# A change to a kernel

A Trainium2 kernel in Tile. Each change is traced through the code before it is run; then its result is given, and at the end why.

## The inputs

From the reference program:

~~~python
D_MODEL = 2048
BATCH = 1
SEQ = 256
DEPTH = 2
CHUNK = 64
Q_BLOCK = 128
NORM_EPS = 1e-6
A_HEADS = 8
A_HEAD_DIM = 128
IDX_HEADS = 16
IDX_DIM = 64
TOPK_MAX = 256
POOL_WINDOWS = (2, 4, 8, 16)
POOL_GROUP = 256
POOL_WIDTH = POOL_GROUP * len(POOL_WINDOWS)
C_HEADS = 8
Q_LORA = 512
KV_LORA = 256
QK_NOPE = 128
QK_ROPE = 64
V_HEAD = 128
ROPE_THETA = 10000.0
LRU_WIDTH = 1024
LRU_BLOCKS = 8
LRU_CONV = 4
LRU_C = 8.0
D_FF = 4096
FFN_CONV = 3
A_WIDTH = A_HEADS * A_HEAD_DIM
AB_IN = 3 * A_WIDTH + IDX_HEADS * IDX_DIM + IDX_DIM + IDX_HEADS + POOL_WIDTH
AB_OUT = A_WIDTH + POOL_WIDTH
CD_IN = Q_LORA + KV_LORA + QK_ROPE + 2 * LRU_WIDTH
CD_OUT = C_HEADS * V_HEAD + LRU_WIDTH
N_EVEN = (DEPTH + 1) // 2
N_ODD = DEPTH // 2
kernel_name = 'hybrid_dsa_pool_mla_rglru_convffn'
~~~

The reference program's inputs, by name, type and shape:

~~~text
x: float32 [1, 256, 2048]
positions: int32 [1, 256]
mix_pre_g: float32 [2, 2048]
mix_post_g: float32 [2, 2048]
ffn_pre_g: float32 [2, 2048]
ffn_post_g: float32 [2, 2048]
ffn_up: float32 [2, 2048, 8192]
ffn_conv_w: float32 [2, 3, 8192]
ffn_conv_b: float32 [2, 8192]
ffn_down: float32 [2, 4096, 2048]
ab_w_in: float32 [1, 2048, 5200]
pool_w: float32 [1, 4, 256, 256]
pool_b: float32 [1, 4, 256]
pool_scale: float32 [1, 1024]
ab_w_out: float32 [1, 2048, 2048]
cd_w_in: float32 [1, 2048, 2880]
q_norm_g: float32 [1, 512]
w_q_up: float32 [1, 512, 1536]
kv_norm_g: float32 [1, 256]
w_kv_up: float32 [1, 256, 2048]
lru_conv_w: float32 [1, 4, 1024]
lru_conv_b: float32 [1, 1024]
lru_wa: float32 [1, 8, 128, 128]
lru_ba: float32 [1, 1024]
lru_wx: float32 [1, 8, 128, 128]
lru_bx: float32 [1, 1024]
lru_lambda: float32 [1, 1024]
cd_w_out: float32 [1, 2048, 2048]
~~~

## The kernel

This version passes the check below. Parts that the changes do not touch are left out, as marked.

~~~python
import math
from contextlib import ExitStack
import concourse.bass as bass
import concourse.tile as tile
from concourse import mybir
from concourse.masks import make_identity
from concourse._compat import with_exitstack
F32 = mybir.dt.float32
F32R = mybir.dt.float32r
I32 = mybir.dt.int32
AF = mybir.ActivationFunctionType
ALU = mybir.AluOpType
AX = mybir.AxisListType
P = 128
T = 256
D = 2048
KD = D // P
DFF = 4096
EPS = 1e-6
NEG = -1e30
RAWS = 4
PIECES = 5
HP = 400
LP = 500
KEEP_WARM = 4
WARM = 8
HOLD = 3
ROOT = 15
EARLY = 6
SINGLE = 2
LRU_EARLY = 4
AHEAD = 4
BEF = 3
_VECS = [
# ... lines 35 to 39 left out
_COL = {}
# ... lines 41 to 46 left out
NPK = _n + 17
@with_exitstack
def trunk(ctx: ExitStack, tc: tile.TileContext, a: dict, out: bass.AP):
    nc = tc.nc
    cpool = ctx.enter_context(tc.tile_pool(name="cpool", bufs=1))
    hpool = ctx.enter_context(tc.tile_pool(name="hpool", bufs=1))
    wpool = ctx.enter_context(tc.tile_pool(name="wpool", bufs=RAWS))
    spool = ctx.enter_context(tc.tile_pool(name="spool", bufs=1))
    psum = ctx.enter_context(tc.tile_pool(name="psum", bufs=8, space=bass.MemoryType.PSUM))
    cnt = [0]
    def nm(s):
        cnt[0] += 1
        return f"{s}_{cnt[0]}"
    def w1(shape=None, dt=F32):
        return spool.tile(shape or [P, T], dt, tag="w1", name=nm("w1"), bufs=5)
    def w2(shape):
        return spool.tile(shape, F32, tag="w2", name=nm("w2"), bufs=7)
    def acc_bank(shape):
        return psum.tile(shape, F32, tag="ps", name=nm("acc"))
    def ms_bank(shape):
        return psum.tile(shape, F32, tag="ps", name=nm("ms"))
    xT = cpool.tile([P, KD, T], F32, tag="xT", name="xT")
    pk = cpool.tile([P, NPK], F32, tag="pk", name="pk")
    ident = cpool.tile([P, P], F32, tag="ident", name="ident")
    ones = cpool.tile([P, P], F32, tag="ones", name="ones")
    nc.gpsimd.memset(ones, 1.0)
    one1 = cpool.tile([1, 2], F32, tag="one1", name="one1")
    nc.gpsimd.memset(one1, 1.0)
    eps_c = cpool.tile([P, 3], F32, tag="eps", name="eps_c")
# ... lines 76 to 78 left out
    def load_table(after=None):
        def go():
            nc.scalar.activation(eps_c[:, 1:2], eps_c[:, 0:1], AF.Abs_reciprocal_sqrt)
        if after is None:
            go()
        else:
            with tc.issue_after(after.ins):
                go()
    def col(name, vec, i):
        c0, w = _COL[name]
        return pk[:, c0 + vec * w + i:c0 + vec * w + i + 1]
    jobs = []
    state = {"piece": 0, "take": 0, "count": 0, "seq": 0, "hold": 0, "after": (), "stop": 1 << 30}
    def plan(tag, src, cw, ks, n, single=0):
        k0 = 0
        while k0 < ks:
            m = min(n, ks - k0) if k0 >= single else 1
            jobs.append({"tag": tag, "src": src, "k0": k0, "n": m, "cw": cw, "raw": None})
            k0 += m
    def plan2(tag0, src0, tag1, src1, cw, ks, n, single=0):
        i = len(jobs)
        plan(tag0, src0, cw, ks, n, single)
        plan(tag1, src1, cw, ks, n, single)
        m = (len(jobs) - i) // 2
        jobs[i:] = [jobs[i + x % 2 * m + x // 2] for x in range(2 * m)]
    def load_x(k0, k1):
        nc.sync.dma_start(xT[:, k0:k1, :], a["xT"][:, k0:k1, :])
    def emit_dma(j):
        if j["raw"] is None:
            if "x" in j:
                load_x(*j["x"])
            t = wpool.tile([P, j["n"], j["cw"]], F32, tag="wr", name=nm("wr"), bufs=RAWS)
            src = j["src"][j["k0"] * P:(j["k0"] + j["n"]) * P, :]
            nc.sync.dma_start(t, src.rearrange("(k p) c -> p k c", p=P))
            j["raw"] = t
    def emit_piece(j):
        emit_dma(j)
        hi = wpool.tile([P, j["n"], j["cw"]], F32R, tag="wh", name=nm("wh"), bufs=PIECES)
        lo = wpool.tile([P, j["n"], j["cw"]], F32R, tag="wl", name=nm("wl"), bufs=PIECES)
        with ExitStack() as es:
            if state["hold"]:
                for i in state["after"]:
                    es.enter_context(tc.issue_after(i.ins))
                state["hold"] -= 1
            state["act"] = nc.scalar.copy(hi, j["raw"])
            state["dve"] = nc.vector.tensor_tensor(lo, j["raw"], hi.bitcast(F32), op=ALU.subtract)
        j["hi"], j["lo"] = hi, lo
    def behind_pieces(fn):
        with tc.issue_after(state["act"].ins), tc.issue_after(state["dve"].ins):
            return fn()
    def ahead(upto):
        while state["piece"] < min(upto, len(jobs), state["stop"]):
            emit_piece(jobs[state["piece"]])
            state["piece"] += 1
        for j in jobs[state["piece"]:state["piece"] + RAWS - 1]:
            emit_dma(j)
    def take(tag):
        i = state["take"]
        state["take"] += 1
        ahead(i + PIECES - 1)
        j = jobs[i]
        assert j["tag"] == tag, (j["tag"], tag)
        return j["hi"], j["lo"], j["k0"], j["n"]
    queue = []
    def later(pieces, fn):
        state["seq"] += 1
        queue.append((state["count"] + pieces, state["seq"], fn))
    def between(mm):
        state["count"] += 1
        while True:
            due = sorted(q for q in queue if q[0] <= state["count"])
            if not due:
                return
            queue.remove(due[0])
            with tc.issue_after(mm.ins):
                due[0][2]()
    def flush():
        while queue:
            q = min(queue)
            queue.remove(q)
            q[2]()
    F4 = [P] * 4
    WIDE = [(0,), (1,), (2,), (3,)]
    def three(ps, wh, wl, x, k, start, stop):
        nc.tensor.matmul(ps, wh, x.hi(k), start=start, stop=False, skip_group_check=True)
        nc.tensor.matmul(ps, wl, x.hi(k), start=False, stop=False, skip_group_check=True)
        return nc.tensor.matmul(ps, wh, x.lo(k), start=False, stop=stop, skip_group_check=True)
    def product(banks, layout, widths, pieces, x, ks, korder, before_last=None):
        nb = len(layout)
        last = pieces[-1][2] + pieces[-1][3] == ks
        tiles = [(hi, lo, kk, k0 + kk) for hi, lo, k0, n in pieces for kk in range(n)]
        if last:
            groups = [[(t, b) for t in tiles] for b in range(nb)]
        else:
            groups = [[(t, b) for t in tiles for b in range(nb)]]
        for group in groups:
            apart = [(*t, b, slice(P * layout[b][0], P * layout[b][0] + P)) for t, b in group if type(layout[b]) is tuple]
            for hi, lo, kk, i, b, c in apart:
                mm = nc.tensor.matmul(banks[b], hi[:, kk, c], x.both(korder[i] if korder else i), start=i == 0, stop=False,
                                      skip_group_check=True)
            for hi, lo, kk, i, b, c in apart:
                mm = nc.tensor.matmul(banks[b][:, 0, :], lo[:, kk, c], x.hi(korder[i] if korder else i), start=False,
                                      stop=i == ks - 1, skip_group_check=True)
            for (hi, lo, kk, i), b in group:
                if type(layout[b]) is tuple:
                    continue
                if last and before_last is not None and b == nb - 1 and i == tiles[-2][3]:
                    before_last(banks)
                k = korder[i] if korder else i
                for j, m in enumerate(layout[b]):
                    c = slice(P * m, P * m + widths[m])
                    mm = three(banks[b][:widths[m], j, :], hi[:, kk, c], lo[:, kk, c], x, k,
                               i == 0 and j == 0, i == ks - 1 and j == len(layout[b]) - 1)
        for _ in pieces:
            between(mm)
    def chunk(tag, x, ks, widths, korder=None, layout=None, before_last=None):
        n = len(widths)
        if layout is None:
            layout = [list(range(i, min(i + 2, n))) for i in range(0, n, 2)]
        banks = [acc_bank([P, 2, T]) for _ in layout]
        done = 0
        while done < ks:
            pieces = [take(tag)]
            if before_last is not None and done + 2 * pieces[0][3] == ks:
                pieces.append(take(tag))
            product(banks, layout, widths, pieces, x, ks, korder, before_last)
            done += sum(x[3] for x in pieces)
        return banks
    def chunk2(tag0, tag1, x, ks):
        banks = [[make([P, 2, T]) for _ in range(2)] for make in (acc_bank, ms_bank)]
        done = 0
        while done < ks:
            for tag, bk in zip((tag0, tag1), banks):
                piece = take(tag)
                if done == 0:
                    hi, lo, _, n = piece
                    for w, xx in ((hi, x.hi), (lo, x.hi), (hi, x.lo)):
                        for m in range(4):
                            mm = nc.tensor.matmul(bk[m // 2][:, m % 2, :], w[:, 0, P * m:P * m + P], xx(0),
                                             start=w is hi and xx == x.hi and m % 2 == 0, stop=False, skip_group_check=True)
                    if n == 1:
                        between(mm)
                        continue
                    piece = (hi[:, 1:n, :], lo[:, 1:n, :], 1, n - 1)
                product(bk, [[0, 1], [2, 3]], F4, [piece], x, ks, None)
            done = piece[2] + piece[3]
        return banks
    def merge(dst, bank):
        t = w1()
        nc.scalar.copy(t, bank[:, 1, :])
        nc.vector.tensor_tensor(dst, bank[:, 0, :], t, op=ALU.add)
    def tok_chunk(tag, x, ks, cw):
        banks = [acc_bank([P, cw]) for _ in range(2)]
        done = 0
        while done < ks:
            hi, lo, k0, n = take(tag)
            last = done + n == ks
            if last:
                order = [(k, b) for b in range(2) for k in range(n)]
            else:
                order = [(k, b) for k in range(n) for b in range(2)]
            for kk, b in order:
                k = k0 + kk
                xhk, xlk = x.hi(k)[:, b * P:(b + 1) * P], x.lo(k)[:, b * P:(b + 1) * P]
                nc.tensor.matmul(banks[b], xhk, hi[:, kk, :], start=done + kk == 0, stop=False)
                nc.tensor.matmul(banks[b], xhk, lo[:, kk, :], start=False, stop=False)
                mm = nc.tensor.matmul(banks[b], xlk, hi[:, kk, :], start=False, stop=done + kk == ks - 1)
            done += n
            between(mm)
        return banks
    def H(i, dt=F32):
        return hpool.tile([P, 8, T], dt, tag=f"H{i}", name=nm(f"H{i}"))
    def big(idx, dt=F32):
        return [H(i, dt) for i in idx]
    class Halves:
        def __init__(self, idx):
            self.t = [hpool.tile([P, 4, 2, T], F32R, tag=f"H{i}", name=nm(f"H{i}")) for i in idx]
        def hi(self, k):
            return self.t[k // 4][:, k % 4, 0, :]
        def lo(self, k):
            return self.t[k // 4][:, k % 4, 1, :]
        def both(self, k):
            return self.t[k // 4][:, k % 4, :, :]
        def __add__(self, other):
            r = Halves(())
            r.t = self.t + other.t
            return r
    def at(b):
        def f(k, n=None):
            t = b[k // 8]
            return t[:, k % 8, :] if n is None else t[:, k % 8:k % 8 + n, :]
        return f
    def split(src, hi, lo):
        i = nc.scalar.copy(hi, src)
        nc.vector.tensor_tensor(lo, src, hi.bitcast(F32), op=ALU.subtract)
        return i
    def bc(r, n=2):
        return r[:, None, :].to_broadcast([P, n, T])
    def root(ps, n, tag, with_table=None, with_step=None):
        r = spool.tile([P, T], F32, tag=f"r_{tag}", name=nm("rstd"))
        t = w1()
        i = nc.scalar.activation(r, ps, AF.Abs_reciprocal_sqrt, bias=eps_c[:, 0:1], scale=1.0 / n)
        early = with_table(r, i) if with_table else None
        nc.vector.scalar_tensor_tensor(t, r, -0.5 / n, r, op0=ALU.mult, op1=ALU.mult)
        nc.vector.scalar_tensor_tensor(t, ps, n * EPS, t, op0=ALU.add, op1=ALU.mult)
        if with_step:
            with_step(t, early)
        nc.vector.scalar_tensor_tensor(r, t, 1.5, r, op0=ALU.add, op1=ALU.mult)
        return r
    def rstd_from(parts, n, tag):
        ps = ms_bank([P, T])
        for i, s in enumerate(parts):
            nc.tensor.matmul(ps, ones, s, start=i == 0, stop=i == len(parts) - 1)
        return root(ps, n, tag)
    def columns(r, scale=1.0):
        c = spool.tile([P, 2], F32, tag="rcol", name=nm("rcol"), bufs=2)
        ps = ms_bank([P, 2])
        for i in range(2):
            nc.tensor.matmul(ps[:, i:i + 1], r[0:1, i * P:(i + 1) * P], one1[:, 0:1], start=True, stop=True)
        nc.vector.tensor_scalar(c, ps, scale, None, op0=ALU.mult)
        return c
    def x_squares():
        s = spool.tile([P, 2, T], F32, tag="s_pre", name=nm("sq"))
        for k in range(0, KD, 2):
            if k == 0:
                nc.scalar.activation(s, xT[:, 0:2, :], AF.Square)
            else:
                t = w2([P, 2, T])
                nc.scalar.activation(t, xT[:, k:k + 2, :], AF.Square)
                nc.vector.tensor_tensor(s, s, t, op=ALU.add)
        return [s[:, 0, :], s[:, 1, :]]
    def pre(gname, layer, k, x):
        g = col(gname, layer, k)
        i = nc.scalar.activation(x.hi(k), xT[:, k, :], AF.Copy, scale=g)
        return i, nc.vector.scalar_tensor_tensor(x.lo(k), xT[:, k, :], g, x.hi(k).bitcast(F32), op0=ALU.mult, op1=ALU.subtract)
    def squares(parts, k0, st):
        for i, ps in enumerate(parts):
            k = k0 + i
            t = st["s"] if k == 0 else w1()
            sq = nc.scalar.activation(t, ps, AF.Square)
            if k >= KD - 2:
                st["tail"].append(t)
            elif k > 0:
                nc.vector.tensor_tensor(st["s"], st["s"], t, op=ALU.add)
        return sq
    def gained(parts, k0, gname, layer, mg):
        for i, ps in enumerate(parts):
            nc.scalar.activation(mg(k0 + i), ps, AF.Copy, scale=col(gname, layer, k0 + i))
    def residual(mg, st, gname, layer, x):
        wm = ms_bank([P, T])
        for _ in range(KEEP_WARM):
            nc.tensor.matmul(wm, ones, st["tail"][-1], start=True, stop=True)
        first = st["first"]
        def table(r, act):
            u, d = w1(), w1()
            nc.vector.tensor_tensor(u, first[:, 0, :], r, op=ALU.mult)
            nc.vector.tensor_tensor(x.hi(0), u, first[:, 1, :], op=ALU.add)
            nc.gpsimd.tensor_tensor(d, first[:, 1, :], x.hi(0).bitcast(F32), op=ALU.subtract)
            with tc.issue_after(act.ins):
                st["rest"]()
            return u, d
        def low(t, ud):
            u, d = ud
            nc.vector.scalar_tensor_tensor(u, t, 1.5, u, op0=ALU.add, op1=ALU.mult)
            st["low"] = nc.vector.tensor_tensor(x.lo(0), d, u, op=ALU.add)
        rs = root(st["ps"], D, "post", table, low)
        def step(k, n):
            xs = xT[:, k:k + n, :]
            t = w2([P, n, T])
            nc.vector.tensor_tensor(t, mg(k, n), bc(rs, n), op=ALU.mult)
            nc.vector.tensor_tensor(xs, xs, t, op=ALU.add)
            for i in range(max(k, 1), k + n):
                did = pre(gname, layer, i, x)
                if i == 1:
                    state.update(after=did, hold=HOLD, stop=1 << 30)
# ... lines 354 to 363 left out
    def last_sum(pref, layer, o, ks, gname, u, gb):
# ... lines 365 to 373 left out
        ss = spool.tile([P, 2, 4], F32, tag="sm", name="ss", bufs=4)
        pre_b = spool.tile([P, 2], F32, tag="rcol", name=nm("pre"), bufs=2)
        pre_n = spool.tile([P, 2], F32, tag="rcol", name=nm("pre"), bufs=2)
        rs = spool.tile([P, 2], F32, tag="rcs", name="rs")
        tn = spool.tile([P, 2], F32, tag="lz", name="tn")
        def part(c):
            return slice(512 * c, 512 * c + 512)
        def take_out(c, b, bank):
            nc.scalar.activation(w2([P, 512]), bank, AF.Square, accum_out=ss[:, b, c:c + 1])
            nc.vector.tensor_tensor(u[b][:, part(c)], bank, gb[:, part(c)], op=ALU.mult)
# ... lines 384 to 391 left out
        banks = [acc_bank([P, 512]) for _ in range(2)]
        def products(b, tiles):
            for hi, lo, kk, k in tiles:
                xh, xl = o.hi(k)[:, b * P:(b + 1) * P], o.lo(k)[:, b * P:(b + 1) * P]
                nc.tensor.matmul(banks[b], xh, hi[:, kk, :], start=k == 0, stop=False)
                nc.tensor.matmul(banks[b], xh, lo[:, kk, :], start=False, stop=False)
                mm = nc.tensor.matmul(banks[b], xl, hi[:, kk, :], start=False, stop=k == ks - 1)
            return mm
        def last_root(b):
            r, t, s = rs[:, b:b + 1], tn[:, b:b + 1], ss[:, b, 3:4]
            nc.scalar.activation(r, s, AF.Abs_reciprocal_sqrt, bias=pre_b[:, b:b + 1], scale=1.0 / D)
            nc.vector.scalar_tensor_tensor(t, r, -0.5 / D, r, op0=ALU.mult, op1=ALU.mult)
            nc.vector.scalar_tensor_tensor(t, s, pre_n[:, b:b + 1], t, op0=ALU.add, op1=ALU.mult)
            nc.vector.scalar_tensor_tensor(r, t, 1.5, r, op0=ALU.add, op1=ALU.mult)
        def scaled(b, c):
            v = u[b][:, part(c)]
            if c % 2:
                nc.scalar.activation(v, v, AF.Copy, scale=rs[:, b:b + 1])
            else:
                nc.vector.tensor_scalar(v, v, rs[:, b:b + 1], None, op0=ALU.mult)
        def back(b, c):
            pt = ms_bank([P, 4, P])
            for j in range(4):
                nc.tensor.transpose(pt[:, j, :], u[b][:, 512 * c + P * j:512 * c + P * j + P], ident)
            xs = xT[:, 4 * c:4 * c + 4, b * P:(b + 1) * P]
            nc.vector.tensor_tensor(xs, xs, pt, op=ALU.add)
            nc.sync.dma_start(out[:, 4 * c:4 * c + 4, b * P:(b + 1) * P], xs)
        done = 0
        while done < ks - AHEAD:
            hi, lo, k0, n = take(f"{pref}3")
            for kk in range(n):
                for b in range(2):
                    mm = products(b, [(hi, lo, kk, k0 + kk)])
            done += n
            between(mm)
        tiles = []
        while done < ks:
# ... lines 429 to 449 left out
    def head(score_mm, qscale, bias, v_of, oh_, ol_, gap=2, end=None):
        def scores():
            ps = ms_bank([P, 3 * P])
            score_mm(ps)
            s = w2([P, 3 * P])
            mx = spool.tile([P, 8], F32, tag="sm", name=nm("sm"), bufs=4)
            for i, sl in enumerate((S0, S1)):
                nc.vector.scalar_tensor_tensor(s[:, sl], ps[:, sl], qscale[:, i:i + 1], bias[:, sl], op0=ALU.mult, op1=ALU.add)
                nc.vector.tensor_reduce(mx[:, i:i + 1], s[:, sl], op=ALU.max, axis=AX.X, negate=True)
            for i, sl in enumerate((S0, S1)):
                nc.scalar.activation(s[:, sl], s[:, sl], AF.Exp, bias=mx[:, i:i + 1], accum_out=mx[:, 2 + i:3 + i])
            nc.vector.reciprocal(mx[:, 4:6], mx[:, 2:4])
            for i, sl in enumerate((S0, S1)):
                nc.scalar.activation(s[:, sl], s[:, sl], AF.Copy, scale=mx[:, 4 + i:5 + i])
            later(gap, lambda: transposes(s))
        def transposes(s):
            pt = ms_bank([P, 3 * P])
            for i in range(3):
                nc.tensor.transpose(pt[:, i * P:(i + 1) * P], s[:, i * P:(i + 1) * P], ident)
            pT = w2([P, 3 * P])
            nc.scalar.copy(pT, pt)
            later(2, lambda: values(pT))
        def values(pT):
            o = ms_bank([P, T])
            nc.tensor.matmul(o, v_of(0), pT[:, 0:T], start=True, stop=False, skip_group_check=True)
            nc.tensor.matmul(o[:, P:T], v_of(1), pT[:, T:], start=False, stop=True, skip_group_check=True)
            i = split(o, oh_, ol_)
            if end is not None:
                end(i)
        return scores
    ab, cd = a["ab_w_in"], a["cd_w_in"]
    AB_Q, AB_K, AB_V, AB_QI, AB_KI, AB_U = 0, 1024, 2048, 3072, 4096, 4176
# ... lines 482 to 486 left out
        def __init__(self, ap, order):
            self.ap, self.order = ap, order
        def __getitem__(self, key):
            k0 = self.order[key[0].start // P] * P
            return self.ap[k0:k0 + key[0].stop - key[0].start, :]
    for c in range(4):
        plan(f"abo{c}", a["ab_w_out"][:, 512 * c:512 * c + 512], 512, 16, 2)
    def plan_ffn(layer):
        up = a["ffn_up"][layer]
        for c in range(8):
            g, v = up[:, 512 * c:512 * c + 512], up[:, DFF + 512 * c:DFF + 512 * c + 512]
            if c == 0:
                plan2(f"g{layer}{c}", g, f"v{layer}{c}", v, 512, 16, 2)
            else:
                plan(f"g{layer}{c}", g, 512, 16, 2)
                plan(f"v{layer}{c}", v, 512, 16, 2)
        for c in range(4):
            plan(f"d{layer}{c}", a["ffn_down"][layer][:, 512 * c:512 * c + 512], 512, 32, 2)
    plan_ffn(0)
    plan2("xl0", cd[:, 832:1344], "xl1", cd[:, 1344:1856], 512, 16, 2)
    plan("cq", cd[:, 0:512], 512, 16, 2)
    plan("ckv", cd[:, 512:832], 320, 16, 2)
    for i in range(2):
        plan(f"qu{i}", a["w_q_up"][:, 768 * i:768 * i + 768], 768, 4, 1)
        for g in (2 * i, 2 * i + 1):
            plan(f"kv{g}", a["w_kv_up"][:, 512 * g:512 * g + 512], 512, 2, 2)
        plan(f"yg{i}", cd[:, 1856 + 512 * i:2368 + 512 * i], 512, 16, 2)
    CD_ORDER = [0, 1, 2, 3, 8, 9, 10, 11, 4, 5, 6, 7, 12, 13, 14, 15]
    for c in range(4):
        plan(f"cdo{c}", _Rows(a["cd_w_out"][:, 512 * c:512 * c + 512], CD_ORDER), 512, 16, 2)
    plan_ffn(1)
    emit_dma(jobs[0])
    nc.scalar.dma_start(pk[:, 0:KD], a["pk"][:, 0:KD])
    nc.scalar.dma_start(xT[:, 0:1, :], a["xT"][:, 0:1, :])
    load_table()
    emit_dma(jobs[1])
    load_x(1, 2)
    for k in range(2, KD, 2):
        jobs[k + 1]["x"] = (k, k + 2)
    for i in range(2, RAWS + 1):
        emit_dma(jobs[i])
    later(8, lambda: nc.sync.dma_start(pk[:, KD:], a["pk"][:, KD:]))
    wm = ms_bank([P, P])
    for _ in range(WARM):
        nc.tensor.matmul(wm, ones, ones, start=True, stop=True)
    make_identity(nc, ident)
    xg = Halves((0, 1, 2, 3))
    def first_pre(k):
        for i in (k, k + 1):
            pre("mix_pre_g", 0, i, xg)
    pre("mix_pre_g", 0, 0, xg)
    ahead(2)
    pre("mix_pre_g", 0, 1, xg)
    ahead(4)
    first_pre(2)
    for k in range(4, KD, 2):
        later(k - 3, lambda k=k: first_pre(k))
    R = {}
    def squared():
        R["sq"] = x_squares()
    def rooted():
        R["rp"] = rstd_from(R.pop("sq") if "sq" in R else x_squares(), D, "pre")
    def raw_evac(banks, dst, k):
        for b, bank in enumerate(banks):
            nc.scalar.copy(dst[:, k + 2 * b:k + 2 * b + 2, :], bank)
    qi = H(6)
    later(12, lambda: behind_pieces(squared))
    first, second = chunk2("qi0", "qi1", xg, 16)
    raw_evac(first + second, qi, 0)
    bki, = chunk("ki", xg, 16, [80])
    ki2 = spool.tile([P, T], F32, tag="krz0", name="ki2")
    wT = spool.tile([P, 2, 16], F32, tag="wT", name="wT")
    def keys():
        rooted()
        rp = R["rp"]
        nc.vector.tensor_tensor(ki2[0:64, :], bki[0:64, 0, :], rp[0:64, :], op=ALU.mult)
        nc.vector.tensor_tensor(ki2[64:P, :], bki[0:64, 0, :], rp[0:64, :], op=ALU.mult)
        wi = w1([16, T])
        nc.vector.tensor_tensor(wi, bki[64:80, 0, :], rp[64:80, :], op=ALU.mult)
        def weights():
            R["rcol"] = columns(rp)
            wps = ms_bank([P, 2, 16])
            for i in range(2):
                nc.tensor.transpose(wps[:, i, :], wi[:, i * P:(i + 1) * P], ident[0:16, 0:16])
            for i in range(2):
                nc.vector.tensor_scalar(wT[:, i, :], wps[:, i, :], R["rcol"][:, i:i + 1], 2.0 ** -5, op0=ALU.mult, op1=ALU.mult)
        later(2, weights)
    later(1, keys)
    score = spool.tile([P, 3 * P], F32, tag="score", name="score")
    def index_pair(h):
        banks = [ms_bank([P, 3 * P]) for _ in range(2)]
        for sl, qs, ks in ((S0, S0, S0), (S1, slice(P, T), slice(0, T))):
            for j, lg in enumerate(banks):
                pr = slice(64 * j, 64 * j + 64)
                nc.tensor.matmul(lg[:, sl], qi[pr, h // 2, qs], ki2[pr, ks], start=True, stop=True)
        for j, lg in enumerate(banks):
            rl = w2([P, 3 * P])
            nc.scalar.activation(rl, lg, AF.Relu)
            for i, sl in enumerate((S0, S1)):
                w = wT[:, i, h + j:h + j + 1]
                if h + j == 0:
                    nc.vector.tensor_scalar(score[:, sl], rl[:, sl], w, None, op0=ALU.mult)
                else:
                    nc.vector.scalar_tensor_tensor(score[:, sl], rl[:, sl], w, score[:, sl], op0=ALU.mult, op1=ALU.add)
    def select():
        nc.gpsimd.memset(score[0:64, 64:128], -3.0e38)
        nc.gpsimd.memset(score[0:64, P + 192:P + 256], -3.0e38)
        for sl in (S0, S1):
            for r in range(8):
                m8 = spool.tile([P, 8], F32, tag="m8", name=nm("m8"), bufs=2)
                nc.vector.max(m8, score[:, sl])
                nc.vector.match_replace(out=score[:, sl], in_to_replace=m8, in_values=score[:, sl], imm_value=-3.4e38)
        nc.vector.tensor_scalar(score, score, -3.39e38, NEG, op0=ALU.is_gt, op1=ALU.mult)
# ... lines 600 to 604 left out
    for i in range(2):
        for b, bank in enumerate(tok_chunk(f"ab{AB_V + 512 * i}", xg, 16, 512)):
            nc.scalar.activation(vv[:, b, 512 * i:512 * i + 512], bank, AF.Copy, scale=R["rcol"][:, b:b + 1])
    rcs = spool.tile([P, 2], F32, tag="rcs", name="rcs")
    nc.vector.tensor_scalar(rcs, R["rcol"], 128 ** -0.5, None, op0=ALU.mult)
    rp = R["rp"]
    q, kk_ = H(4), H(5)
    ao = Halves((8, 9, 10, 11))
    def dsa_scores(h):
        def f(ps):
            nc.tensor.matmul(ps[:, S0], q[:, h, 0:P], kk_[:, h, 0:P], start=True, stop=True)
            nc.tensor.matmul(ps[:, S1], q[:, h, P:T], kk_[:, h, :], start=True, stop=True)
        return f
    def dsa_head(h, end=None):
        return head(dsa_scores(h), rcs, score, lambda b: vv[:, b, P * h:P * h + P], ao.hi(h), ao.lo(h), end=end)
    for i in range(2):
        for m, bank in enumerate(chunk(f"ab{AB_Q + 512 * i}", xg, 16, F4, layout=WIDE)):
            merge(q[:, 4 * i + m, :], bank)
        for m, bank in enumerate(chunk(f"ab{AB_K + 512 * i}", xg, 16, F4, layout=WIDE)):
            merge(kk_[:, 4 * i + m, :], bank)
            if m % 2:
                kp = kk_[:, 4 * i + m - 1:4 * i + m + 1, :]
                nc.vector.tensor_tensor(kp, kp, bc(rp), op=ALU.mult)
        for h in range(4 * i, 4 * i + 4):
            later(2 + 3 * (h % 4), dsa_head(h, load_table if h == 7 else None))
    pw = H(6)
    nc.gpsimd.dma_start(pw, a["pool_w"].rearrange("(k p) d -> p k d", p=P))
    rc0 = _COL["rcount"][0]
    PAD = 16
    def pool_group(g, banks):
# ... lines 635 to 637 left out
        for j in range(2):
            merge(u[:, j, PAD:], banks[j])
        nc.vector.tensor_tensor(u[:, :, PAD:], u[:, :, PAD:], bc(rp), op=ALU.mult)
        s, lo_ = u, 0
        for j in range(g + 1):
# ... lines 643 to 651 left out
        nc.vector.tensor_tensor(pl[:, :, 0:win - 1], pl[:, :, 0:win - 1], u[:, :, PAD:PAD + win - 1], op=ALU.subtract)
        def product():
            for m in range(2):
                o = ms_bank([P, T])
                for k in range(2):
                    nc.tensor.matmul(o, pw[:, 2 * g + k, m * P:(m + 1) * P], pl[:, k, :], start=k == 0, stop=k == 1)
                bt = w1()
                t = 2 * g + m
                nc.vector.tensor_scalar(bt, o, col("pool_b", 0, t), col("pool_scale", 0, t), op0=ALU.add, op1=ALU.mult)
                split(bt, ao.hi(8 + t), ao.lo(8 + t))
        later(3 + g % 2, product)
    for i in range(2):
        banks = chunk(f"ab{AB_U + 512 * i}", xg, 16, F4, layout=WIDE)
        for b in range(2):
            pool_group(2 * i + b, banks[2 * b:2 * b + 2])
    def out_proj(pref, layer, o, ks, gname, mg, then, korder=None):
        st = {"s": spool.tile([P, T], F32, tag="s_post", name=nm("sq")), "tail": []}
        for c in range(3):
            banks = chunk(f"{pref}{c}", o, ks, F4, korder, WIDE)
            parts = [mg(4 * c + m) for m in range(4)]
            for m in range(4):
                merge(parts[m], banks[m])
            squares(parts, 4 * c, st)
            gained(parts, 4 * c, gname, layer, mg)
        if then is not None:
            st["first"] = spool.tile([P, 2, T], F32, tag="s_pre", name=nm("first"))
            for i, src in enumerate((mg(0), xT[:, 0, :])):
                nc.scalar.activation(st["first"][:, i, :], src, AF.Copy, scale=col(*then, 0))
        st["ps"] = ms_bank([P, T])
        def early(banks):
            for m in range(2):
                merge(mg(12 + m), banks[m])
            squares(parts[:2], 12, st)
            nc.tensor.matmul(st["ps"], ones, st["s"], start=True, stop=False)
        state["stop"] = state["take"] + ks // 2 + BEF
        parts = [mg(12), mg(13)]
        banks = chunk(f"{pref}3", o, ks, F4, korder, [(0,), (1,), [2], [3]], early)
        parts += [banks[2][:, 0, :], banks[3][:, 0, :]]
        sq = squares(parts[2:], 14, st)
        for i, t in enumerate(st["tail"]):
            nc.tensor.matmul(st["ps"], ones, t, start=False, stop=i == 1)
        with tc.issue_after(sq.ins):
            gained(parts[:2], 12, gname, layer, mg)
        st["rest"] = lambda: gained(parts[2:], 14, gname, layer, mg)
        return st
    mg = at(big((0, 1)))
    st = out_proj("abo", 0, ao, 16, "mix_post_g", mg, ("ffn_pre_g", 0))
    flush()
    def ffn(layer, mg, st, xgi, hi_, mgi):
        xg = Halves(xgi)
        residual(mg, st, "ffn_pre_g", layer, xg)
        hid = Halves(hi_)
        last = []
        def conv(banks, c, b, half):
            u = w2([P, 2, 2 + T])
            t = w2([P, 2, T])
            nc.gpsimd.memset(u[:, :, 0:2], 0.0)
            if len(banks) == 4:
                for j in range(2):
                    merge(u[:, j, 2:], banks[2 * b + j])
                nc.vector.tensor_tensor(u[:, :, 2:], u[:, :, 2:], bc(R["rp"]), op=ALU.mult)
            else:
                nc.vector.tensor_tensor(u[:, :, 2:], banks[b], bc(R["rp"]), op=ALU.mult)
            for j in range(2):
                i = 32 * half + 4 * c + 2 * b + j
                cw = [col("ffn_conv_w", 3 * layer + x, i) for x in range(3)]
                nc.scalar.activation(t[:, j, :], u[:, j, 2:], AF.Identity, scale=cw[2], bias=col("ffn_conv_b", layer, i))
                nc.vector.scalar_tensor_tensor(t[:, j, :], u[:, j, 1:1 + T], cw[1], t[:, j, :], op0=ALU.mult, op1=ALU.add)
                nc.vector.scalar_tensor_tensor(t[:, j, :], u[:, j, 0:T], cw[0], t[:, j, :], op0=ALU.mult, op1=ALU.add)
            return t
        for c in range(8):
            if c == 0:
                later(ROOT, rooted)
                gb, vb = chunk2(f"g{layer}{c}", f"v{layer}{c}", xg, 16)
            else:
                gb = chunk(f"g{layer}{c}", xg, 16, F4, layout=WIDE)
            gates = []
            for b in range(2):
                t = conv(gb, c, b, 0)
                nc.scalar.activation(t, t, AF.Gelu_apprx_tanh)
                gates.append(t)
            if c:
                vb = chunk(f"v{layer}{c}", xg, 16, F4, layout=WIDE)
            for b in range(2):
                t = conv(vb, c, b, 1)
# ... lines 737 to 745 left out
        mg2 = at(big(mgi))
        st2 = out_proj(f"d{layer}", layer, hid, 32, "ffn_post_g", mg2, ("mix_pre_g", 1) if layer == 0 else None)
        return mg2, st2
    cs = spool.tile([P, 2, T], F32, tag="cs", name="cs")
    cosb, sinb = cs[:, 0, :], cs[:, 1, :]
    lam = spool.tile([P, 8], F32, tag="lam", name="lam")
    lz = spool.tile([P, 8], F32, tag="lz", name="lz")
    lw = spool.tile([P, 8], F32, tag="lw", name="lw")
    def tables():
# ... lines 755 to 775 left out
        MAGIC = 1.5 * 2.0 ** 23
# ... lines 777 to 786 left out
            nc.vector.tensor_scalar(kf, ang, 1.0 / per, None, op0=ALU.mult)
            nc.vector.tensor_scalar(kf, kf, MAGIC, None, op0=ALU.add)
            nc.vector.tensor_scalar(kf, kf, MAGIC, None, op0=ALU.subtract)
            for c in (c1, c2, c3):
                nc.vector.scalar_tensor_tensor(ang, kf, -c, ang, op0=ALU.mult, op1=ALU.add)
        reduce_by(2048.0)
        reduce_by(1.0)
        PI_IN = 3.1415925
        nc.vector.tensor_scalar(ang, ang, PI_IN, -PI_IN, op0=ALU.min, op1=ALU.max)
        nc.scalar.activation(sinb, ang, AF.Sin)
        nc.vector.scalar_tensor_tensor(ang, ang, -1.0, ang, op0=ALU.mult, op1=ALU.max)
        nc.vector.tensor_scalar(ang, ang, -1.0, math.pi / 2, op0=ALU.mult, op1=ALU.add)
        load_table(nc.scalar.activation(cosb, ang, AF.Sin))
    mg, st = ffn(0, mg, st, (2, 3, 4, 5), (6, 7, 8, 9, 10, 11, 0, 1), (2, 3))
    xg = Halves((4, 5, 6, 10))
    residual(mg, st, "mix_pre_g", 1, xg)
    gw = H(9)
    gwv = gw.rearrange("p k t -> p (k t)").rearrange("p (x n d) -> p x n d", x=2, n=8)
    nc.gpsimd.dma_start(gwv[:, 0], a["lru_wa"].rearrange("(n p) d -> p n d", p=P))
    nc.gpsimd.dma_start(gwv[:, 1], a["lru_wx"].rearrange("(n p) d -> p n d", p=P))
    hl = H(11)
    def lru_conv(bank, k):
        u = w2([P, 2, 3 + T])
        nc.gpsimd.memset(u[:, :, 0:3], 0.0)
        nc.vector.tensor_tensor(u[:, :, 3:], bank, bc(R["rp"]), op=ALU.mult)
        for j in range(2):
            i = k + j
            cw = [col("lru_conv_w", x, i) for x in range(4)]
            xc = hl[:, i, :]
            nc.scalar.activation(xc, u[:, j, 3:], AF.Identity, scale=cw[3], bias=col("lru_conv_b", 0, i))
            for x in (2, 1, 0):
                nc.vector.scalar_tensor_tensor(xc, u[:, j, x:x + T], cw[x], xc, op0=ALU.mult, op1=ALU.add)
    gth, gin = H(2), H(3)
    def lru_gates(k):
        for x, (bias, dst) in enumerate((("lru_ba", gth), ("lru_bx", gin))):
            gp = ms_bank([P, 2, T])
            for j in range(2):
                nc.tensor.matmul(gp[:, j, :], gwv[:, x, k + j, :], hl[:, k + j, :], start=True, stop=True)
            for j in range(2):
                nc.scalar.activation(dst[:, k + j, :], gp[:, j, :], AF.Sigmoid, bias=col(bias, 0, k + j))
        for j in range(2):
            nc.scalar.activation(gth[:, k + j, :], gth[:, k + j, :], AF.Tanh, scale=lam[:, k + j:k + j + 1])
    def low(fn, k):
        with tc.high_priority(offset=-LP):
            fn(k)
    def lru_pair(k):
        xc, th, gi = (t[:, k:k + 2, :] for t in (hl, gth, gin))
        t = w2([P, 2, T])
        nc.scalar.activation(t, th, AF.Abs_reciprocal_sqrt, scale=-1.0, bias=1.0)
        nc.scalar.activation(t, t, AF.Square)
        nc.vector.tensor_tensor(xc, xc, gi, op=ALU.mult)
        nc.vector.scalar_tensor_tensor(gi, th, -1.0, t, op0=ALU.add, op1=ALU.mult)
        nc.vector.scalar_tensor_tensor(t, gi, 2.0, t, op0=ALU.add, op1=ALU.mult)
        nc.vector.tensor_tensor(xc, xc, t, op=ALU.mult)
        nc.vector.scalar_tensor_tensor(gi, th, 1.0, t, op0=ALU.add, op1=ALU.mult)
        nc.scalar.activation(t, th, AF.Abs_reciprocal_sqrt, scale=-2.0 ** 96, bias=tiny_c)
        nc.vector.tensor_tensor(th, th, t, op=ALU.mult)
        nc.vector.scalar_tensor_tensor(t, th, 2.0 ** 95, t, op0=ALU.mult, op1=ALU.mult)
        nc.vector.scalar_tensor_tensor(t, t, 1.5, th, op0=ALU.add, op1=ALU.mult)
        nc.vector.scalar_tensor_tensor(xc, t, -2.0 ** 49, xc, op0=ALU.mult, op1=ALU.mult)
        for j in range(2):
            nc.vector.tensor_tensor_scan(hl[:, k + j, :], gi[:, j, :], xc[:, j, :], 0.0, op0=ALU.mult, op1=ALU.add)
    later(ROOT, rooted)
    first, second = chunk2("xl0", "xl1", xg, 16)
    rp = R["rp"]
    for k in range(0, 8, 2):
        lru_conv((first + second)[k // 2], k)
    for k in range(0, 8, 2):
        later((3, 4, 7, 8)[k // 2], lambda k=k: lru_gates(k))
        if k < LRU_EARLY:
            later((6, 8, 11, 14)[k // 2], lambda k=k: low(lru_pair, k))
    cbias = spool.tile([P, 3 * P], F32, tag="score", name="cbias")
    nc.gpsimd.memset(cbias, 0.0)
    nc.gpsimd.memset(cbias[0:64, 64:128], NEG)
    nc.gpsimd.memset(cbias[0:64, P + 192:P + 256], NEG)
    cq = Halves((0,))
    ckv = Halves((1,))
    def latent(banks, n, gname, c, size, rtag):
        s = spool.tile([P, T], F32, tag="s_post", name=nm("sq"))
        for b in range(n // 2):
            t = w2([P, 2, T])
            nc.vector.tensor_tensor(t, banks[b], bc(rp), op=ALU.mult)
            for j in range(2):
                k = 2 * b + j
                g = col(gname, 0, k)
                nc.scalar.activation(c.hi(k), t[:, j, :], AF.Copy, scale=g)
                nc.vector.scalar_tensor_tensor(c.lo(k), t[:, j, :], g, c.hi(k).bitcast(F32), op0=ALU.mult, op1=ALU.subtract)
                if k == 0:
                    nc.scalar.activation(s, t[:, j, :], AF.Square)
                else:
                    t2 = w1()
                    nc.scalar.activation(t2, t[:, j, :], AF.Square)
                    i = nc.vector.tensor_tensor(s, s, t2, op=ALU.add)
        R["latent"] = i
        def root():
            R[rtag] = rstd_from([s], size, rtag)
        return root
    bq = chunk("cq", xg, 16, F4)
    with tc.high_priority(offset=HP):
        later(4, latent(bq, 4, "q_norm_g", cq, 512, "post"))
    bkv = chunk("ckv", xg, 16, [P, P, 64])
    with tc.high_priority(offset=HP):
        later(2, latent(bkv, 2, "kv_norm_g", ckv, 256, "kv"))
    for k in range(LRU_EARLY, 8, 2):
        with tc.issue_after(R["latent"].ins):
            low(lru_pair, k)
    krz = [spool.tile([P, T], F32, tag=f"krz{i}", name=f"krz{i}") for i in range(2)]
    for i in range(2):
        nc.gpsimd.memset(krz[i], 0.0)
    kx = w2([32, 2, T])
    for i in range(2):
        sp = slice(32 * i, 32 * i + 32)
        nc.vector.tensor_tensor(kx[:, i, :], bkv[1][sp, 0, :], rp[sp, :], op=ALU.mult)
    kc, ks_ = w2([32, 2, T]), w2([32, 2, T])
    nc.vector.tensor_tensor(kc, kx, cosb[0:32, None, :].to_broadcast([32, 2, T]), op=ALU.mult)
    nc.vector.tensor_tensor(ks_, kx, sinb[0:32, None, :].to_broadcast([32, 2, T]), op=ALU.mult)
    for i in range(2):
        nc.gpsimd.tensor_tensor(krz[i][64 * i:64 * i + 32, :], kc[:, 0, :], ks_[:, 1, :], op=ALU.subtract)
        nc.gpsimd.tensor_tensor(krz[i][64 * i + 32:64 * i + 64, :], kc[:, 1, :], ks_[:, 0, :], op=ALU.add)
    qn, kn = H(7), H(8)
    v = H(9)
    qr = [spool.tile([P, T], F32, tag=f"qr{i}", name=f"qr{i}") for i in range(4)]
    vv = v.rearrange("p k t -> p (k t)").rearrange("p (b c) -> p b c", b=2)
    def query(g):
        banks = chunk(f"qu{g}", cq, 4, [P] * 6)
        raw_evac(banks[:2], qn, 4 * g)
        t1, t2 = w2([P, 2, T]), w2([P, 2, T])
        nc.vector.tensor_tensor(t1, banks[2], bc(cosb), op=ALU.mult)
        nc.vector.tensor_tensor(t2, banks[2], bc(sinb), op=ALU.mult)
        for h in range(4):
            sp = slice(32 * h, 32 * h + 32)
            dst = qr[2 * g + h // 2]
            d0 = 64 * (h % 2)
            eng = nc.vector if h < 2 else nc.gpsimd
            eng.tensor_tensor(dst[d0:d0 + 32, :], t1[sp, 0, :], t2[sp, 1, :], op=ALU.subtract)
            eng.tensor_tensor(dst[d0 + 32:d0 + 64, :], t1[sp, 1, :], t2[sp, 0, :], op=ALU.add)
    def key_value(g):
        hi, lo, _, _ = take(f"kv{g}")
        bk = ms_bank([P, 2, T])
        bv = ms_bank([P, 2, T])
        wh, wl = (w.rearrange("p k (h c) -> p k h c", h=2) for w in (hi, lo))
        for j in range(2):
            for k in range(2):
                three(bk[:, j, :], wh[:, k, j, 0:P], wl[:, k, j, 0:P], ckv, k, k == 0 and j == 0, k == 1 and j == 1)
        for b in range(2):
            for k in range(2):
                xhk, xlk = ckv.hi(k)[:, b * P:(b + 1) * P], ckv.lo(k)[:, b * P:(b + 1) * P]
                nc.tensor.matmul(bv[:, b, :], xhk, wh[:, k, :, P:], start=k == 0 and b == 0, stop=False, skip_group_check=True)
                nc.tensor.matmul(bv[:, b, :], xhk, wl[:, k, :, P:], start=False, stop=False, skip_group_check=True)
                mm = nc.tensor.matmul(bv[:, b, :], xlk, wh[:, k, :, P:], start=False, stop=k == 1 and b == 1, skip_group_check=True)
        between(mm)
        nc.vector.tensor_tensor(kn[:, 2 * g:2 * g + 2, :], bk, bc(R["kv"]), op=ALU.mult)
        for b in range(2):
            nc.scalar.activation(vv[:, b, T * g:T * g + T], bv[:, b, :], AF.Copy, scale=R["vcol"][:, b:b + 1])
    def value_columns():
        R["vcol"] = columns(R["kv"])
        R["qcol"] = columns(R["post"], 192 ** -0.5)
    oc = Halves((2, 3))
    def mla_scores(h):
        def f(ps):
            z, r = krz[h % 2], qr[h // 2]
            nc.tensor.matmul(ps[:, S0], qn[:, h, 0:P], kn[:, h, 0:P], start=True, stop=False)
            nc.tensor.matmul(ps[:, S0], r[:, 0:P], z[:, 0:P], start=False, stop=True)
            nc.tensor.matmul(ps[:, S1], qn[:, h, P:T], kn[:, h, :], start=True, stop=False)
            nc.tensor.matmul(ps[:, S1], r[:, P:T], z, start=False, stop=True)
        return f
    def mla_head(h):
        return head(mla_scores(h), R["qcol"], cbias, lambda b: vv[:, b, P * h:P * h + P], oc.hi(h), oc.lo(h))
    def gate_evac(banks, k0):
        for b, bank in enumerate(banks):
            k = k0 + 2 * b
            y = w2([P, 2, T])
            nc.vector.tensor_tensor(y, bank, bc(rp), op=ALU.mult)
            nc.scalar.activation(y, y, AF.Gelu_apprx_tanh)
            nc.vector.tensor_tensor(y, y, hl[:, k:k + 2, :], op=ALU.mult)
            t = od.t[k // 4][:, k % 4:k % 4 + 2, :, :]
            i = split(y, t[:, :, 0, :], t[:, :, 1, :])
        return i
    for g in range(2):
# ... lines 966 to 970 left out
        for h in range(4 * g, 4 * g + 4):
            later(1 + 2 * (h % 4), mla_head(h))
        yb = chunk(f"yg{g}", xg, 16, F4)
        if g == 0:
            yb0 = yb
# ... lines 976 to 982 left out
_WEIGHTS = {
# ... lines 984 to 988 left out
def _layout(inputs):
# ... lines 990 to 998 left out
    cols.append(np.tile(freq, 4).reshape(P, 1))
# ... lines 1000 to 1008 left out
def kernel(**inputs):
# ... lines 1010 to 1015 left out
    for n, arr in arrays.items():
        feed[f"in_{n}"] = arr
        args[n] = nc.dram_tensor(f"in_{n}", arr.shape, mybir.dt.from_np(arr.dtype), kind="ExternalInput").ap()
    o = nc.dram_tensor("out_x", (P, KD, T), F32, kind="ExternalOutput").ap()
# ... lines 1020 to 1024 left out
~~~

## The check

Each version is built for the chip and then run in the instruction-level simulator with its race detector on. The run must end, and the outputs must be finite and agree with the reference within bounds. A version can fail by a data race, a semaphore race, a deadlock, NaN or inf, wrong values, a read of memory that it has not written, or a refusal by the build. The simulator fills memory that was never written with NaN and refuses most reads of bytes that still belong to an earlier tile. Tile gives a tile its slot at its first write; tiles of one tag take their slots in the order in which the code first writes them, while other ready work may be reordered; a deadlock over slots is found when the kernel is built. The race detector takes semaphore waits and drains, with what follows from them, as order. Queue order serves between TensorE's matmuls and transposes, except in the row-tile case below; on another engine it does not order a compute instruction's write after an earlier compute instruction's read, whatever the distance. It also counts as data races, when nothing orders them, two engines on one PSUM bank and 32-partition quadrant, reads included; two matmuls from different row tiles of one tiling mode into one bank and quadrant; and two Pool instructions in which different Q7 cores both read or both write the same 16 partitions, the cores being counted from each operand's start partition. A wait on an engine's compute instruction covers its earlier compute instructions. Most reads of SBUF or PSUM bytes last written under another tensor's name are refused, padding included.

## Change 1, to the kernel above

~~~diff
--- before.py
+++ after.py
@@ -204,23 +204,25 @@
             product(banks, layout, widths, pieces, x, ks, korder, before_last)
             done += sum(x[3] for x in pieces)
         return banks
-    def chunk2(tag0, tag1, x, ks):
-        banks = [[make([P, 2, T]) for _ in range(2)] for make in (acc_bank, ms_bank)]
+    SEVEN = [WIDE, [(0,), (1,), [2, 3]]]
+    def chunk2(tag0, tag1, x, ks, layouts=SEVEN):
+        banks = [[acc_bank([P, 2, T]) for _ in lay] for lay in layouts]
         done = 0
         while done < ks:
-            for tag, bk in zip((tag0, tag1), banks):
+            for tag, lay, bk in zip((tag0, tag1), layouts, banks):
                 piece = take(tag)
                 if done == 0:
                     hi, lo, _, n = piece
+                    where = [(m, b, j, type(ms) is tuple) for b, ms in enumerate(lay) for j, m in enumerate(ms)]
                     for w, xx in ((hi, x.hi), (lo, x.hi), (hi, x.lo)):
-                        for m in range(4):
-                            mm = nc.tensor.matmul(bk[m // 2][:, m % 2, :], w[:, 0, P * m:P * m + P], xx(0),
-                                             start=w is hi and xx == x.hi and m % 2 == 0, stop=False, skip_group_check=True)
+                        for m, b, j, apart in where:
+                            mm = nc.tensor.matmul(bk[b][:, 1 if apart and xx == x.lo else j, :], w[:, 0, P * m:P * m + P], xx(0),
+                                                  start=w is hi and xx == x.hi and j == 0, stop=False, skip_group_check=True)
                     if n == 1:
                         between(mm)
                         continue
                     piece = (hi[:, 1:n, :], lo[:, 1:n, :], 1, n - 1)
-                product(bk, [[0, 1], [2, 3]], F4, [piece], x, ks, None)
+                product(bk, lay, F4, [piece], x, ks, None)
             done = piece[2] + piece[3]
         return banks
     def merge(dst, bank):
@@ -517,7 +519,7 @@
     plan_ffn(1)
     emit_dma(jobs[0])
     nc.scalar.dma_start(pk[:, 0:KD], a["pk"][:, 0:KD])
-    nc.scalar.dma_start(xT[:, 0:1, :], a["xT"][:, 0:1, :])
+    load_x(0, 1)
     load_table()
     emit_dma(jobs[1])
     load_x(1, 2)
@@ -552,7 +554,9 @@
     qi = H(6)
     later(12, lambda: behind_pieces(squared))
     first, second = chunk2("qi0", "qi1", xg, 16)
-    raw_evac(first + second, qi, 0)
+    for m, bank in enumerate(first + second[:2]):
+        merge(qi[:, m, :], bank)
+    raw_evac(second[2:], qi, 6)
     bki, = chunk("ki", xg, 16, [80])
     ki2 = spool.tile([P, T], F32, tag="krz0", name="ki2")
     wT = spool.tile([P, 2, 16], F32, tag="wT", name="wT")
@@ -706,12 +710,12 @@
             u = w2([P, 2, 2 + T])
             t = w2([P, 2, T])
             nc.gpsimd.memset(u[:, :, 0:2], 0.0)
-            if len(banks) == 4:
+            if 2 * b + 1 < len(banks):
                 for j in range(2):
                     merge(u[:, j, 2:], banks[2 * b + j])
                 nc.vector.tensor_tensor(u[:, :, 2:], u[:, :, 2:], bc(R["rp"]), op=ALU.mult)
             else:
-                nc.vector.tensor_tensor(u[:, :, 2:], banks[b], bc(R["rp"]), op=ALU.mult)
+                nc.vector.tensor_tensor(u[:, :, 2:], banks[2 * b], bc(R["rp"]), op=ALU.mult)
             for j in range(2):
                 i = 32 * half + 4 * c + 2 * b + j
                 cw = [col("ffn_conv_w", 3 * layer + x, i) for x in range(3)]
@@ -805,10 +809,15 @@
     nc.gpsimd.dma_start(gwv[:, 0], a["lru_wa"].rearrange("(n p) d -> p n d", p=P))
     nc.gpsimd.dma_start(gwv[:, 1], a["lru_wx"].rearrange("(n p) d -> p n d", p=P))
     hl = H(11)
-    def lru_conv(bank, k):
+    def lru_conv(banks, k):
         u = w2([P, 2, 3 + T])
         nc.gpsimd.memset(u[:, :, 0:3], 0.0)
-        nc.vector.tensor_tensor(u[:, :, 3:], bank, bc(R["rp"]), op=ALU.mult)
+        if len(banks) == 2:
+            for j in range(2):
+                merge(u[:, j, 3:], banks[j])
+            nc.vector.tensor_tensor(u[:, :, 3:], u[:, :, 3:], bc(R["rp"]), op=ALU.mult)
+        else:
+            nc.vector.tensor_tensor(u[:, :, 3:], banks[0], bc(R["rp"]), op=ALU.mult)
         for j in range(2):
             i = k + j
             cw = [col("lru_conv_w", x, i) for x in range(4)]
@@ -850,7 +859,7 @@
     first, second = chunk2("xl0", "xl1", xg, 16)
     rp = R["rp"]
     for k in range(0, 8, 2):
-        lru_conv((first + second)[k // 2], k)
+        lru_conv((first[0:2], first[2:4], second[0:2], second[2:])[k // 2], k)
     for k in range(0, 8, 2):
         later((3, 4, 7, 8)[k // 2], lambda k=k: lru_gates(k))
         if k < LRU_EARLY:
@@ -865,7 +874,12 @@
         s = spool.tile([P, T], F32, tag="s_post", name=nm("sq"))
         for b in range(n // 2):
             t = w2([P, 2, T])
-            nc.vector.tensor_tensor(t, banks[b], bc(rp), op=ALU.mult)
+            if len(banks) == 4:
+                for j in range(2):
+                    merge(t[:, j, :], banks[2 * b + j])
+                nc.vector.tensor_tensor(t, t, bc(rp), op=ALU.mult)
+            else:
+                nc.vector.tensor_tensor(t, banks[b], bc(rp), op=ALU.mult)
             for j in range(2):
                 k = 2 * b + j
                 g = col(gname, 0, k)
@@ -881,7 +895,7 @@
         def root():
             R[rtag] = rstd_from([s], size, rtag)
         return root
-    bq = chunk("cq", xg, 16, F4)
+    bq = chunk("cq", xg, 16, F4, layout=WIDE)
     with tc.high_priority(offset=HP):
         later(4, latent(bq, 4, "q_norm_g", cq, 512, "post"))
     bkv = chunk("ckv", xg, 16, [P, P, 64])
~~~

### Trace

1. Hunks in order.
   - `chunk2` gains `layouts=SEVEN`. It takes four PSUM tiles for the first tag and three for the second (tag "ps", 8 slots). The first k-tile's matmuls are re-indexed, and `product` gets `lay`.
   - The first x tile moves from `nc.scalar.dma_start` to `load_x(0, 1)` on the sync queue.
   - The qi evacuation becomes six `merge` calls into `qi[:, 0..5]` (tag w1) and one `raw_evac` at 6.
   - `conv` changes its test and its index.
   - `lru_conv` takes a list of banks and merges two of them into `u` (w2, w1).
   - The `lru_conv` caller slices 4 + 3 banks into four groups.
   - `latent` merges when given four banks.
   - `cq` uses `layout=WIDE`: 4 banks where there were 2.

2. Bank contents at k = 0, first tag (WIDE). `where` is (0,0,0,True), (1,1,0,True), (2,2,0,True), (3,3,0,True).
   - Pass 1 (hi, x.hi) writes half 0 of each bank with start=True, which clears the written bits of the whole 2 KiB bank.
   - Pass 2 (lo, x.hi) adds into half 0.
   - Pass 3 (hi, x.lo) goes to half 1, through `1 if apart and xx == x.lo else j`, with start=False.
   - Does half 1 add onto an old tile's bytes? The Trainium skill's PSUM page says a start clears the bits of the whole bank in the quadrants written, and a matmul without it overwrites where the bit is clear. All 128 partitions are written, so half 1 is overwritten. `x.lo` is a bound method compared with `==`, which holds for the same object and function.

3. Second tag, `[(0,), (1,), [2, 3]]`. `where` is (0,0,0,True), (1,1,0,True), (2,2,0,False), (3,2,1,False).
   - In bank 2, m=2 starts with j=0, then m=3 writes half 1 with start=False onto cleared bits.
   - Pass 3 for bank 2 keeps j, so both halves accumulate in place.
   - No second start hits bank 2, because `j == 0` gates it.

4. The rest of the accumulation through `product`.
   - Where n = 2, the first piece is trimmed to `(hi[:, 1:n, :], lo[:, 1:n, :], 1, 1)`. Then i=1, so `start=i == 0` is False and nothing is cleared again.
   - For tuple entries `x.both(i)` has shape [P, 2, 256], 512 columns, matching `banks[b]` and filling one bank. Half 0 gets hi·xhi and half 1 gets hi·xlo; lo·xhi is added to half 0. That agrees with step 2's placement.
   - For `[2, 3]`, `three` writes j=0 and j=1 with `start` False.
   - Middle piece, k0=8: one group over 2 tiles and 3 banks; the `apart` loops skip bank 2 and the plain loop takes it.
   - Last piece, k0=14: `last` is true and `nb` is 3, giving one group per bank. A bank-2 group has `apart` empty and a tuple group skips the plain loop, yet `mm` is set in every group. `before_last` is None.
   - In the ffn and `xl` pairs `done` moves 2, 4, ..., 16. In the ffn and `xl` pairs each piece reaches `between` once, 16 in all, since n = 2.

5. Is `SEVEN` bound when the default is evaluated? `WIDE` is defined above `product`, and `SEVEN` is the line just before the `def`. Nothing there is late.

6. PSUM slots in the three kinds of `chunk2`.
   - qi: the warm bank `wm` has no reader and is done. The printed queued work during the loop (`first_pre`, the pk DMA, `squared`) takes no bank. Seven are held, and `ki` takes the eighth.
   - ffn: `later(ROOT, rooted)` fires at count 15, inside the 16 pieces, and `rstd_from` takes one `ms_bank`: 7 + 1 = 8. It fits exactly. `flush()` emptied the queue before `ffn(0)`.
   - xl: the same 7 + 1.

7. Could the seven banks deadlock with tiles still live from `out_proj`? Live at that point are banks 2 and 3 of chunk 3, `st["ps"]`, and `wm`.
   - Banks 2 and 3 are freed by `squares` and by `st["rest"]()`, issued behind the root's activation. `st["ps"]` is freed by the root's DVE steps.
   - None of these reads a `chunk2` product, so a PE stall on a slot ends once ACT and DVE go on. The hold itself only puts pieces behind `pre`, from the same residual, which needs no new bank.
   - Part of `residual` is left out (lines 354 to 363), so its unseen lines are not judged. On the printed lines no cycle exists.

8. Does the eighth bank come back? `root` reads `ps` in two instructions, both depending on its own matmuls and earlier DVE work. The mixed bank is read with `bc(R["rp"])`, so it waits for `rooted`, which is already emitted. `rooted` does not wait for the mixed bank, so there is no cycle.

9. Consumers' indices.
   - qi: m=0..3 from `first`, m=4,5 from `second[:2]`, and `raw_evac(second[2:], qi, 6)` writes slots 6 and 7. All eight are written once, in the former column order.
   - `conv`, gate with 4 banks: b=0 has 1 < 4 and b=1 has 3 < 4, so both merge. Value at c=0 with 3 banks: b=0 has 1 < 3 and merges banks 0 and 1; b=1 has 3 < 3 false and reads `banks[2]`, the [2, 3] bank. At c ≥ 1 there are 4 banks, all merged.
   - `lru_conv`: groups are first[0:2], first[2:4], second[0:2], second[2:]. Lengths 2, 2, 2, 1; the last reads `banks[0]`, holding k=6 and 7.
   - `latent`: cq gives four banks, b=0 and 1 merging 0,1 and 2,3. ckv gives two banks and keeps the old branch.

10. Race question on `merge`: ACT reads `bank[:, 1, :]` while PE may still add lo·xhi to half 0 of the same bank and quadrants. Region tracking alone would leave a conflict. Tile serializes any same-bank pair of two engines within a tensor, so the copy waits for the last PE write. The DVE add then needs `t` from that copy, so ACT and DVE do not overlap either. Each add has one PSUM input and SBUF `t`, which is legal for VectorE.

11. `u` in `lru_conv`: GpSimd memsets columns 0:3, the merges write 3: for both j, and the in-place multiply follows on DVE. Every byte is written under the name `u` before the shifted reads. `t` in `latent` is wholly written by two merges before its multiply. Tile orders these accesses.

12. cq with four banks: `lru_gates` fires at 3, 4, 7 and 8 with two banks each.
   - At 3 and 4 there can be 4 + 2 + 2 = 8. Sigmoids free the gate banks and need only `hl`, `gwv` and `pk`. At 7 and 8 the later gates reuse them.
   - cq's first slots come from the bank that `rooted` took and from `chunk2` banks released by the `lru_conv` merges; both precede in code and need no cq result.
   - `ckv` then takes two banks, and the cq root one; all come after `latent` reads cq.

13. w1 (5 slots) and w2 (7) under priorities.
   - `latent` runs at high priority and its `t` follows the low-priority `lru_pair(0)` and `lru_pair(2)` tiles in w2 order. Those two need only gates 0 and 2, issued at counts 3 and 4, before cq ends. They do not need cq's banks freed, so the order delays and does not lock.
   - w1 merge tiles are each freed by the following DVE add, whose target `u` or `t` has a slot already obtainable. Six merges in qi rotate through five slots with no later dependency.

14. `load_x(0, 1)` writes the same `xT[:, 0:1, :]` under the same name; the readers `pre` and `x_squares` wait on that DMA through Tile. k=1 and the pairs from 2 on are still loaded, so no column of xT is missing or loaded twice.

15. Weighing: no wrong index, uncleared half or slot cycle appears on the printed lines. The riskiest new access is the start=False write of hi·xlo to half 1 at k=0, closed by the bank-wide clear of the `j == 0` start. The remaining doubt is the exact 7 + 1 fit in PSUM beside unseen lines of `residual` and `ffn`. The forecast is a pass.

Verdict before the run: it passes the check (chance of passing: 87 in 100).

### Result

The version passed the check.

## Why change 1 passed

A near version read memory that it had not written, or went out of bounds:

~~~text
RuntimeError: Attempt to read data for psum tensor acc_1641_9668 (id: 210) accessed memory that's potentially conflicting with
  - acc_1592_9374 (line 65, id: 197)
~~~

From that version to this one:

~~~diff
--- before.py
+++ after.py
@@ -875,5 +875,5 @@
         for b in range(n // 2):
             t = w2([P, 2, T])
-            if len(banks) == n:
+            if len(banks) == 4:
                 for j in range(2):
                     merge(t[:, j, :], banks[2 * b + j])
~~~

`latent` now serves two bank layouts. With `layout=WIDE`, `cq` gives four banks, each holding one 128-column group in two halves that `merge` must add. `ckv` keeps the default layout, `[[0, 1], [2]]`: two banks. Its bank 0 holds two finished groups side by side. Its bank 1 is written only by `three` into `banks[b][:widths[m], j, :]` with width 64 and j = 0, so 64 partitions of half 0.

The line that keeps them apart is `if len(banks) == 4:`. For `ckv` it is false, and `banks[0]` is multiplied by `bc(rp)` as before.

The near version tests `len(banks) == n`. For `cq`, 4 == 4 gives the same branch. For `ckv`, n = 2 and two banks make it true, so `merge(t[:, j, :], banks[2 * b + j])` at j = 1 copies `bank[:, 1, :]` of the bank whose half 1 nobody wrote. The message fits: a read of `acc_1641_9668` meets bytes of the earlier tile `acc_1592_9374`. That `acc_1641_9668` is the second `ckv` bank is likely, not named.

The deciding rule is the check's: most reads of SBUF or PSUM bytes last written under another tensor's name are refused. The PSUM skill page says bytes a matmul does not write keep their old data, so a chip would probably add stale values; not run.

The trace in hindsight. The forecast was right. Step 9 decided it: "ckv gives two banks and keeps the old branch", which holds because 2 is not 4. It did not say what the other branch would read, the half of the second `ckv` bank that no matmul writes, and step 15 named a different riskiest access.



Step 4's "16 in all, since n = 2" is borne out for the ffn and `xl` pairs by their printed plans; the plan of `qi0` and `qi1` is on left-out lines. Step 7 leaves part of `residual` unjudged.

The pass settles, for this build, the doubt about the 7 + 1 PSUM fit.

To carry over. When a helper picks its reading of PSUM banks by their count, work out that count for every caller and check that each half the chosen branch reads was written by that caller's matmuls.
